# A hybrid attention and convolution layer followed by product-key experts

A Trainium2 kernel in Tile, and a series of changes to it. Each change is traced through the code, then its result is given.

The kernel normalises 512 tokens of width 2048, projects them, runs a gated 31-tap convolution beside sliding-window attention, and adds the output projection to the residual in `x1`. A second norm feeds eight product-key heads, which pick 16 experts each; the first 352 tokens are then served by a dense sweep over all experts and the other 160 by indirect row gathers. Weights arrive in the order of `specs`: `stream` loads a unit by DMA, ScalarE and VectorE split it into `w_hi` and `w_lo`, and `unit` hands units out with one loaded ahead, so that three TensorE products make up one full-precision product. Small pieces of work wait in two Python queues that `pump` and `drain` empty between matmuls. Tile derives the semaphores from the accesses of each tile, and tile slots and closed pools pass their bytes on only after the last access to the earlier tile.

## The inputs

The reference program's inputs, by name, type and shape:

~~~text
x: float32 [1, 512, 2048]
positions: int32 [1, 512]
norm1_g: float32 [2048]
w_in: float32 [2048, 3328]
b_in: float32 [3328]
conv_dw_w: float32 [31, 1024]
conv_dw_b: float32 [1024]
conv_ln_g: float32 [1024]
conv_ln_b: float32 [1024]
q_norm_g: float32 [64]
k_norm_g: float32 [64]
attn_sinks: float32 [16]
w_out: float32 [2048, 2048]
norm2_g: float32 [2048]
peer_w_q: float32 [2048, 2048]
peer_sub_keys: float32 [8, 2, 128, 128]
peer_u: float32 [16384, 2048]
peer_v: float32 [16384, 2048]
~~~

## The kernel

This version passes the check below. Parts that the changes do not touch are left out, as marked.

~~~python
import math
from collections import deque
from contextlib import ExitStack
import concourse.bass as bass
import concourse.tile as tile
from concourse import mybir
from concourse._compat import with_exitstack
FT = mybir.dt.float32
FR = mybir.dt.float32r
I32 = mybir.dt.int32
U32 = mybir.dt.uint32
AF = mybir.ActivationFunctionType
OP = mybir.AluOpType
AX = mybir.AxisListType
T, D = 512, 2048
KC = D // 128
NT = T // 128
TD = 352
TA = T - 128
NB = TA - TD
LANES = 128 // NB
SB = 128 // LANES
GT = 16
AHEAD = 9
START = 10
END = 250.0
PUMP = 5.4
CONV_K = 31
HD, NQ = 64, 16
NK, PH, TOPK = 128, 8, 16
EPS = 1e-6
NEG = -1e30
C_N1, C_N2, C_CB, C_LG, C_LB, C_BA, C_BG, C_CW = 0, 16, 32, 40, 48, 56, 64, 72
N_PAR = C_CW + 8 * CONV_K
R_B, R_SK, R_QG, R_KG = 0, 1280, 1296, 1360
N_ROW = 1424
TWO_PI = 2.0 * math.pi
INV_FREQ = [500000.0 ** (-(2.0 * j) / 16.0) for j in range(8)]
def turn_parts():
# ... lines 40 to 42 left out
    for _ in range(5):
# ... lines 44 to 47 left out
        part = Fraction(n) / Fraction(2) ** e
        parts.append(float(part))
        left -= part
    return parts
@with_exitstack
def hymba_layer(ctx: ExitStack, tc: tile.TileContext, xT, pos, par, row, wi, wo, wq, sk, ut, un, vt, vn,
                out_t, out_r, dbg=None):
    nc = tc.nc
    PS = bass.MemoryType.PSUM
    dbg = dbg or {}
    def dump(name, ap):
        if name in dbg:
            nc.sync.dma_start(dbg[name], ap)
    const = ctx.enter_context(tc.tile_pool(name="const", bufs=1))
    ring = ctx.enter_context(tc.tile_pool(name="ring", bufs=1))
    dram = ctx.enter_context(tc.tile_pool(name="dram", bufs=1, space=bass.MemoryType.DRAM))
    mm = ctx.enter_context(tc.tile_pool(name="mm", bufs=4, space=PS))
    aux = ctx.enter_context(tc.tile_pool(name="aux", bufs=4, space=PS))
    def aux_bank(shape, name):
        return aux.tile(shape, FT, name=name, tag="aux")
    queues = (deque(), deque())
    def later(cost, fn, *a, low=False):
        queues[low].append((cost, fn, a))
    credit = [0.0]
    def pump(us):
        credit[0] = min(credit[0] + us, us)
        for q in queues:
            while q and credit[0] > 0:
                cost, fn, a = q.popleft()
                fn(*a)
                credit[0] -= cost
    def drain(low=True):
        for q in queues[:1 + low]:
            while q:
                _, fn, a = q.popleft()
                fn(*a)
    specs = []
    order = [8, 9, 0, 10, 1, 11, 2, 12, 3, 4, 5, 6, 7]
    for g in order:
        specs += [wi[g, u] for u in range(4)]
    for h in (1, 0):
        for g in range(8):
            specs += [wo[g, 2 * h + u] for u in range(2)]
    for g in range(8):
        specs += [wq[g, u] for u in range(4)]
    def sweep(group):
        return [ut[e, u] for e in range(8 * group, 8 * group + 8) for u in range(2)]
    def fold(group):
        return [vt[group, s, u] for s in range(8) for u in range(2)]
    for g in range(AHEAD):
        specs += sweep(g)
    for g in range(AHEAD, 16):
        specs += sweep(g) + fold(g)
    for g in range(AHEAD):
        specs += fold(g)
    es_raw = ExitStack()
    raws = [(es_raw.enter_context(tc.tile_pool(name="raw0", bufs=1, side="right")), 2)]
    units, nxt = {}, [0, 0]
    def stream(upto):
        while nxt[0] < min(upto, len(specs)):
            i = nxt[0]
            nxt[0] += 1
            raw = raws[-1][0].tile([128, 1024], FT, name="w_raw", bufs=raws[-1][1])
            with tc.high_priority(offset=400 if i >= 4 else 0):
                nc.sync.dma_start(raw, specs[i])
            hi = ring.tile([128, 1024], FR, name="w_hi", bufs=3)
            lo = ring.tile([128, 1024], FR, name="w_lo", bufs=3)
            with tc.high_priority(offset=400):
                nc.scalar.activation(hi, raw, AF.Copy)
                nc.vector.tensor_tensor(lo, raw, hi.bitcast(FT), op=OP.subtract)
            units[i] = (hi, lo)
    def unit(ahead=1):
        i = nxt[1]
        nxt[1] += 1
        stream(i + 1 + ahead)
        return units.pop(i)
    P = const.tile([128, N_PAR], FT, name="par")
    nc.scalar.dma_start(P, par)
    posi = const.tile([128, NT], I32, name="posi")
    nc.scalar.dma_start(posi, pos)
    iof = const.tile([128, 128], FT, name="iof")
    nc.gpsimd.iota(iof, pattern=[[1, 128]], base=0, channel_multiplier=0, allow_small_or_imprecise_dtypes=True)
    dif = const.tile([128, 128], FT, name="dif")
    nc.gpsimd.iota(dif, pattern=[[1, 128]], base=0, channel_multiplier=-1, allow_small_or_imprecise_dtypes=True)
    ident = const.tile([128, 128], FT, name="ident")
    nc.vector.tensor_scalar(ident, dif, 0.0, None, op0=OP.is_equal)
    ones = const.tile([128, 128], FT, name="ones")
    nc.vector.memset(ones, 1.0)
    epsc = const.tile([128, 1], FT, name="epsc")
    nc.vector.memset(epsc, EPS)
    rstd = const.tile([128, T], FT, name="rstd")
    rrow = const.tile([128, NT], FT, name="rrow")
    def par_col(base, c):
        return P[:, base + c:base + c + 1]
    def inv_sqrt(dst, src, scale):
        nc.scalar.activation(dst, src, AF.Sqrt, bias=epsc, scale=scale)
        nc.vector.reciprocal(dst, dst)
    def split(hi, lo, src):
        nc.scalar.activation(hi, src, AF.Copy)
        nc.vector.tensor_tensor(lo, src, hi.bitcast(FT), op=OP.subtract)
    es_mix = ExitStack()
    mixpool = es_mix.enter_context(tc.tile_pool(name="mix", bufs=1, side="right"))
    mix_c = mixpool.tile([128, 8, T], FT, name="mix_c")
    es_a = ExitStack()
    pa_ = es_a.enter_context(tc.tile_pool(name="pa", bufs=1, side="right"))
    es_ma = ExitStack()
    mixpool = es_ma.enter_context(tc.tile_pool(name="mixa", bufs=1, side="right"))
    R = mixpool.tile([128, N_ROW], FT, name="rows")
    cosb = mixpool.tile([128, NT, 8], FT, name="cosb")
    sinb = mixpool.tile([128, NT, 8], FT, name="sinb")
    maskb = mixpool.tile([128, 256], FT, name="maskb")
    nc.vector.tensor_scalar(maskb[:, :128], dif, 0.0, NEG, op0=OP.is_le, op1=OP.mult)
    nc.vector.tensor_scalar(maskb[:, 128:], dif, 0.0, NEG, op0=OP.is_gt, op1=OP.mult)
    def rotary_table():
        MAGIC = 12582912.0
        with tc.tile_pool(name="rot", bufs=1) as rp:
            def t(name):
                return rp.tile([128, NT, 8], FT, name=name)
            posf = rp.tile([128, NT], FT, name="posf")
# ... lines 167 to 174 left out
            def to_half(v, magic=MAGIC):
                nc.vector.tensor_scalar(q, v, magic, magic, op0=OP.add, op1=OP.subtract)
                nc.vector.tensor_tensor(v, v, q, op=OP.subtract)
            terms = []
            for i, c in enumerate(turn_parts()):
                terms.append((a1, c))
                if i < 4:
                    terms.append((a2, c))
            nc.vector.memset(f, 0.0)
            for a, c in reversed(terms):
# ... lines 185 to 189 left out
            LIM = 0.49999997
# ... lines 191 to 195 left out
    mix_a = mixpool.tile([128, 8, T], FT, name="mix_a")
    es_xg = ExitStack()
    xgp = es_xg.enter_context(tc.tile_pool(name="xg", bufs=1, side="right"))
    xh = xgp.tile([128, KC, T], FR, name="xh")
    xl = xgp.tile([128, KC, T], FR, name="xl")
    es_x = ExitStack()
    px = es_x.enter_context(tc.tile_pool(name="px", bufs=1, side="right"))
    ssq = px.tile([128, T], FT, name="ssq", bufs=1)
    for c in range(KC):
        if c % 4 == 0:
            stream(c // 4 + 1)
        xr = px.tile([128, T], FT, name="xr", bufs=4)
# ... lines 208 to 213 left out
        else:
            sq = px.tile([128, T], FT, name="sq", bufs=2)
            nc.scalar.activation(sq, xr, AF.Square)
            nc.vector.tensor_tensor(ssq, ssq, sq, op=OP.add)
    warm_t = const.tile([128, 1], FT, name="warm")
    def warm(func, src):
        nc.scalar.activation(warm_t, src, func)
    def stat(dst, src, scale, rows, after=None):
        src = src if isinstance(src, (list, tuple)) else [src]
        ps = aux_bank([128, NT], "rowstat")
        for t in range(NT):
            for i, a in enumerate(src):
                nc.tensor.matmul(ps[:, t:t + 1], a[:, t * 128:(t + 1) * 128], ones[:a.shape[0], :1],
                                 start=i == 0, stop=i == len(src) - 1)
        inv_sqrt(rows, ps, scale)
        if after is not None:
            warm(after, rows[:, :1])
        pb = aux_bank([128, T], "stat")
        for t in range(NT):
            nc.tensor.matmul(pb[:, t * 128:(t + 1) * 128], rows[:, t:t + 1].to_broadcast([128, 128]), ident,
                             start=True, stop=True)
        if dst is not None:
            nc.scalar.activation(dst, pb, AF.Copy)
        return pb
# ... lines 238 to 242 left out
    def conv_chunk(c, h):
        first = [True]
        def tap(k):
            w = par_col(C_CW, c * CONV_K + k)
            if k == 0:
                nc.vector.tensor_scalar(mix_c[:, c], h[:, :T], w, par_col(C_CB, c), op0=OP.mult, op1=OP.add)
            else:
                nc.vector.scalar_tensor_tensor(mix_c[:, c], h[:, k:k + T], w, mix_c[:, c], op0=OP.mult, op1=OP.add)
        for k in range(CONV_K):
            later(0.66, tap, k, low=True)
    at = ctx.enter_context(ExitStack())
    ap_ = at.enter_context(tc.tile_pool(name="at", bufs=1, side="right"))
    kT = ap_.tile([128, 2, 2, T], FR, name="kT")
    vh = ap_.tile([128, NT, 2, 128], FR, name="vh")
    vl = ap_.tile([128, NT, 2, 128], FR, name="vl")
    def row_group(nb):
        banks = [mm.tile([128, 2, 256], FT, name="mm") for _ in range(2)]
# ... lines 260 to 273 left out
        qr = ap_.tile([128, NT, 4, HD], FT, name="qr", bufs=1)
# ... lines 275 to 280 left out
    def norm_rot(qr, nh, gcol):
        q = qr[:, :, :nh]
        n = NT * nh
        sq = ap_.tile([128, NT, 4, HD], FT, name="qsq", tag="sm", bufs=2)
        ss = ap_.tile([128, NT, 4], FT, name="qss", bufs=1)
# ... lines 286 to 294 left out
        tmp = ap_.tile([128, 4, NT, 4, 8], FT, name="rtmp", bufs=1)
# ... lines 296 to 302 left out
    def do_kv(qr):
# ... lines 304 to 309 left out
        kd = ap_.tile([128, 2, NT, 2, 2, HD], FR, name="kd", tag="qd", bufs=1)
# ... lines 311 to 320 left out
    def do_q(g, qr):
        st = {}
        def prep():
            norm_rot(qr, 4, R_QG)
            qd = ap_.tile([128, NT, 4, 2, HD], FR, name="qd", tag="qd", bufs=1)
            nc.scalar.activation(qd[:, :, :, 0], qr, AF.Copy)
            nc.vector.tensor_tensor(qd[:, :, :, 1], qr, qd[:, :, :, 0].bitcast(FT), op=OP.subtract)
            st["qd"] = qd
            st["qT"] = ap_.tile([128, 4, T], FR, name="qT", bufs=1)
        def trans(h):
            ps = aux_bank([128, T], "qtr")
            for t in range(NT):
                nc.tensor.transpose(ps[:, t * 128:t * 128 + 128],
                                    st["qd"][:, t, h].rearrange("p a d -> p (a d)").bitcast(FT), ident)
            nc.scalar.activation(st["qT"][:, h], ps, AF.Copy)
        def scores(n):
            qT = st["qT"]
            lo = 128 if n == 0 else 0
            sm = ap_.tile([128, 4, 256], FT, name="sm", tag="sm", bufs=2)
            mx = ap_.tile([128, 6, 4], FT, name="mx", bufs=2)
# ... lines 341 to 351 left out
        def soft(n):
# ... lines 353 to 358 left out
            for h in range(4):
                nc.scalar.activation(sm[:, h, lo:], sm[:, h, lo:], AF.Exp, bias=mx[:, 2, h:h + 1],
                                     accum_out=mx[:, 4, h:h + 1])
            nc.vector.tensor_tensor(mx[:, 5], mx[:, 4], mx[:, 3], op=OP.add)
            nc.vector.reciprocal(mx[:, 5], mx[:, 5])
            for h in range(4):
                nc.scalar.activation(sm[:, h, lo:], sm[:, h, lo:], AF.Copy, scale=mx[:, 5, h:h + 1])
        def pv(n):
            sm, mx, lo = st.pop(n)
            parts = []
            for s in range(lo // 128, 2):
# ... lines 370 to 372 left out
                ph = ap_.tile([128, 4, 128], FR, name="ph", bufs=2)
                pl = ap_.tile([128, 4, 128], FR, name="pl", bufs=2)
                split(ph, pl, ps)
                parts.append((n - 1 + s, ph, pl))
            o = aux_bank([128, 2, 128], "pv")
            todo = []
# ... lines 379 to 382 left out
            for i, (a, b) in enumerate(todo):
                nc.tensor.matmul(o, a, b, start=i == 0, stop=i == len(todo) - 1)
            nc.scalar.activation(mix_a[:, 2 * g:2 * g + 2, n * 128:n * 128 + 128], o, AF.Copy)
        later(3.5, prep)
# ... lines 387 to 394 left out
    def q_group(g):
        do_q(g, row_group(1 + g))
    lnp = {}
    def ln_add(c):
        if c == 1:
            lnp["s1"] = lnpool.tile([128, T], FT, name="s1")
            nc.vector.tensor_tensor(lnp["s1"], mix_c[:, 0], mix_c[:, 1], op=OP.add)
        elif c:
            nc.vector.tensor_tensor(lnp["s1"], lnp["s1"], mix_c[:, c], op=OP.add)
    def ln_mean():
        ps = aux_bank([128, T], "lnmu")
        nc.tensor.matmul(ps, ones, lnp["s1"], start=True, stop=True)
        lnp["mu"] = lnpool.tile([128, T], FT, name="mu")
        nc.scalar.activation(lnp["mu"], ps, AF.Copy, scale=1.0 / 1024.0)
    def ln_sub(c):
        nc.vector.tensor_tensor(mix_c[:, c], mix_c[:, c], lnp["mu"], op=OP.subtract)
        if c == 0:
            lnp["ss"] = lnpool.tile([128, T], FT, name="lnss")
            nc.scalar.activation(lnp["ss"], mix_c[:, c], AF.Square)
        else:
            sq = lnpool.tile([128, T], FT, name="lnsq", tag="sq2", bufs=2)
            nc.scalar.activation(sq, mix_c[:, c], AF.Square)
            nc.vector.tensor_tensor(lnp["ss"], lnp["ss"], sq, op=OP.add)
    def ln_stat():
        warm(AF.Sqrt, lnp["ss"][:, :1])
        lnp["r"] = stat(None, lnp["ss"], 1.0 / 1024.0, rrow, after=AF.Silu)
    def ln_out(c):
        nc.vector.tensor_tensor(mix_c[:, c], mix_c[:, c], lnp["r"], op=OP.mult)
        nc.scalar.activation(mix_c[:, c], mix_c[:, c], AF.Silu, scale=par_col(C_LG, c), bias=par_col(C_LB, c))
        split(mh[:, c], ml[:, c], mix_c[:, c])
    def glu_group(g):
        banks = [mm.tile([128, T], FT, name="mm") for _ in range(2)]
# ... lines 427 to 436 left out
        ta = pa_.tile([128, T], FT, name="ta", bufs=1)
        tg = pa_.tile([128, T], FT, name="tg", bufs=1)
        nc.vector.tensor_tensor(tg, banks[1], rstd, op=OP.mult)
        nc.vector.tensor_tensor(ta, banks[0], rstd, op=OP.mult)
        nc.scalar.activation(tg, tg, AF.Sigmoid, bias=par_col(C_BG, g))
        h = pa_.tile([128, CONV_K - 1 + T], FT, name="h", bufs=2)
        nc.gpsimd.memset(h[:, :CONV_K - 1], 0.0)
        nc.vector.scalar_tensor_tensor(h[:, CONV_K - 1:], ta, par_col(C_BA, g), tg, op0=OP.add, op1=OP.mult)
        conv_chunk(g, h)
    qr = row_group(0)
    later(9.0, do_kv, qr)
    for n in order[1:]:
        if n > 8:
            q_group(n - 9)
        else:
            glu_group(n)
    drain(low=False)
    at.close()
    dump("mix_a", mix_a)
    es_xg.close()
    gat = ctx.enter_context(tc.tile_pool(name="gat", bufs=1))
    rawp = ctx.enter_context(tc.tile_pool(name="rawp", bufs=1))
    es_x1 = ExitStack()
    x1p = es_x1.enter_context(tc.tile_pool(name="x1p", bufs=1))
    x1 = x1p.tile([128, KC, T], FT, name="x1")
    es_lm = ExitStack()
    lm = es_lm.enter_context(tc.tile_pool(name="lm", bufs=1))
    mah = lm.tile([128, 8, T], FR, name="mah")
    mal = lm.tile([128, 8, T], FR, name="mal")
# ... lines 466 to 469 left out
    mp = es_m.enter_context(tc.tile_pool(name="mp", bufs=1, side="right"))
    mh = mp.tile([128, 8, T], FR, name="mh")
    ml = mp.tile([128, 8, T], FR, name="ml")
    lnpool = mp
    def urgent(fn, *a):
        with tc.high_priority(offset=200):
            fn(*a)
    for c in range(8):
# ... lines 478 to 482 left out
    ssq2 = mp.tile([128, T], FT, name="ssq2")
    def attn_half(c, bank):
        nc.scalar.activation(x1[:, c], bank, AF.Copy)
    def conv_half(c, bank):
        xr = mp.tile([128, T], FT, name="xr2", bufs=2)
        nc.sync.dma_start(xr, xT[c])
        if c < KC - 2:
            nc.vector.tensor_tensor(xr, bank, xr, op=OP.add)
            nc.vector.tensor_tensor(x1[:, c], x1[:, c], xr, op=OP.add)
        else:
            nc.vector.tensor_tensor(x1[:, c], x1[:, c], xr, op=OP.add)
            nc.vector.tensor_tensor(x1[:, c], bank, x1[:, c], op=OP.add)
        if c == 0:
            nc.scalar.activation(ssq2, x1[:, c], AF.Square)
        elif c == KC - 1:
            warm(AF.Sqrt, ssq2[:, :1])
            lnp["sq"] = mp.tile([128, T], FT, name="sq2", tag="sq2", bufs=2)
            nc.scalar.activation(lnp["sq"], x1[:, c], AF.Square)
        else:
            sq = mp.tile([128, T], FT, name="sq2", tag="sq2", bufs=2)
            nc.scalar.activation(sq, x1[:, c], AF.Square)
            nc.vector.tensor_tensor(ssq2, ssq2, sq, op=OP.add)
    def half_product(ah, al, evac, us):
        for g in range(8):
            banks = [mm.tile([128, T], FT, name="mm") for _ in range(2)]
            for u in range(2):
                hi, lo = unit()
                for kc in range(4):
                    k = 4 * u + kc
                    for j in range(2):
                        s = slice(kc * 256 + j * 128, kc * 256 + j * 128 + 128)
                        nc.tensor.matmul(banks[j], hi[:, s], ah[:, k], start=k == 0, stop=False)
                        nc.tensor.matmul(banks[j], hi[:, s], al[:, k], start=False, stop=False)
                        nc.tensor.matmul(banks[j], lo[:, s], ah[:, k], start=False, stop=k == 7)
                pump(us)
            for j in range(2):
                evac(2 * g + j, banks[j])
# ... lines 520 to 522 left out
    for c in range(8):
        ln_out(c)
    dump("mix_c", mix_c)
    raws.append((rawp, 4))
    half_product(mh, ml, conv_half, 0.0)
    dump("x1", x1)
    yrow = gat.tile([128, D], FT, name="yrow", bufs=1)
    YB = dram.tile([NB, D], FT, name="YB")
    XB = dram.tile([NB, D], FT, name="XB")
    YA = dram.tile([128, D], FT, name="YA")
    def y_init(c4):
        ps = aux_bank([128, 512], "yrow")
        for c in range(4):
            nc.tensor.transpose(ps[:, c * 128:c * 128 + 128], x1[:, 4 * c4 + c, TA:], ident)
        nc.scalar.activation(yrow[:, c4 * 512:c4 * 512 + 512], ps, AF.Copy)
    for c4 in range(3):
        y_init(c4)
    stat(rstd, [ssq2, lnp["sq"]], 1.0 / D, rrow)
    y_init(3)
    nc.scalar.dma_start(YA, yrow)
    es_m.close()
    es_a.close()
    es_mix.close()
    es_raw.close()
    xnp = ctx.enter_context(ExitStack())
    np_ = xnp.enter_context(tc.tile_pool(name="xn", bufs=1, side="right"))
    nh = np_.tile([128, KC, T], FR, name="nh")
    nl = np_.tile([128, KC, T], FR, name="nl")
    es_e = ExitStack()
    eg = es_e.enter_context(tc.tile_pool(name="eg", bufs=1, side="right"))
    E1 = eg.tile([128, NT, PH, TOPK], FT, name="E1")
    E2 = eg.tile([128, NT, PH, TOPK], FT, name="E2")
    GA = eg.tile([128, NT, PH, TOPK], FT, name="GA")
    GA3 = gat.tile([128, 128], FT, name="GA3")
    idx = gat.tile([128, 128], I32, name="idx")
    xrow = gat.tile([128, D], FT, name="xrow", bufs=1)
    GB3 = gat.tile([128, SB], FT, name="GB3")
    idxb = gat.tile([128, SB], I32, name="idxb")
    tkp = ctx.enter_context(ExitStack())
    kp = tkp.enter_context(tc.tile_pool(name="tk", bufs=1, side="right"))
    es_t = ExitStack()
    xtp = es_t.enter_context(tc.tile_pool(name="xtp", bufs=1, side="right"))
    for c4 in range(4):
        ps = aux_bank([128, 512], "xrow")
        pb = aux_bank([128, 512], "xrowb")
        py = aux_bank([128, 512], "yrowb")
        for c in range(4 * c4, 4 * c4 + 4):
            tmp = xtp.tile([128, T], FT, name="xn", bufs=2)
            nc.vector.scalar_tensor_tensor(tmp, x1[:, c], par_col(C_N2, c), rstd, op0=OP.mult, op1=OP.mult)
            split(nh[:, c], nl[:, c], tmp)
            nc.tensor.transpose(ps[:, (c % 4) * 128:(c % 4) * 128 + 128], tmp[:, TA:], ident)
            nc.tensor.transpose(pb[:, (c % 4) * 128:(c % 4) * 128 + 128], tmp[:, TA - 128:TA], ident)
            nc.tensor.transpose(py[:, (c % 4) * 128:(c % 4) * 128 + 128], x1[:, c, TA - 128:TA], ident)
        nc.scalar.activation(xrow[:, c4 * 512:c4 * 512 + 512], ps, AF.Copy)
        for src, to in ((pb, XB), (py, YB)):
            xb = xtp.tile([128, 512], FT, name="xb", bufs=1)
            nc.scalar.activation(xb[128 - NB:], src[128 - NB:], AF.Copy)
            nc.scalar.dma_start(to[:, c4 * 512:c4 * 512 + 512], xb[128 - NB:])
    X1 = [dram.tile([128, TD], FT, name=f"X{c}") for c in range(KC)]
    for c in range(KC):
        nc.scalar.dma_start(X1[c], x1[:, c, :TD])
    es_x1.close()
    es_t.close()
    es_q = ExitStack()
    wqp = es_q.enter_context(tc.tile_pool(name="wqp", bufs=1, side="right"))
    hs = {}
    def top16(vals, inds, src, work):
        nc.vector.max(vals[:, 0:8], src)
        nc.vector.max_index(inds[:, 0:8], vals[:, 0:8], src)
        nc.vector.match_replace(work, vals[:, 0:8], src, -3.0e38)
        nc.vector.max(vals[:, 8:16], work)
        nc.vector.max_index(inds[:, 8:16], vals[:, 8:16], work)
    def head_sub(h, qh, ql, kh, kl):
        vv = kp.tile([128, NT, 2, 16], FT, name="vv", bufs=8)
        ii = kp.tile([128, NT, 2, 16], U32, name="ii", bufs=8)
        hs[h] = {"vv": vv, "ii": ii}
        hs[h]["sub"] = []
        st = kp.tile([128, 2, T], FT, name="subT", bufs=1)
# ... lines 601 to 606 left out
        for tp in range(2):
# ... lines 608 to 612 left out
            sub = kp.tile([128, 2, 2, 128], FT, name="sub", bufs=4)
            nc.scalar.activation(sub, ps, AF.Copy)
            hs[h]["sub"].append(sub)
    def first16(h, t):
        d = hs[h]
        for p in range(2):
            w = kp.tile([128, 128], FT, name="tkw", bufs=2)
            top16(d["vv"][:, t, p], d["ii"][:, t, p], d["sub"][t // 2][:, t % 2, p], w)
    def cands(h):
        d = hs[h]
        vv, ii = d["vv"], d["ii"]
        cand = kp.tile([128, NT, 112], FT, name="cand", bufs=2)
# ... lines 625 to 631 left out
        d["val"] = kp.tile([128, NT, 16], FT, name="val", bufs=2)
        d["ci"] = kp.tile([128, NT, 16], U32, name="ci", bufs=2)
        d["if"] = kp.tile([128, NT, 2, 16], FT, name="iif", bufs=2)
        nc.vector.tensor_copy(d["if"], ii)
    def second16(h, t):
        d = hs[h]
        w = kp.tile([128, 112], FT, name="tkw2", bufs=2)
        top16(d["val"][:, t], d["ci"][:, t], d["cand"][:, t], w)
    def gates(h):
        d = hs[h]
        val = d["val"]
        sm = kp.tile([128, NT], FT, name="gsum", bufs=2)
        e = kp.tile([128, NT, 16], FT, name="gexp", bufs=2)
# ... lines 645 to 650 left out
        it = kp.tile([128, 4, NT, 16], U32, name="dec_i", bufs=1)
        ft = kp.tile([128, 5, NT, 16], FT, name="dec_f", bufs=1)
# ... lines 653 to 666 left out
    def decode(h, half):
        d = hs[h]
        src = d["rc"][:, 2 * half]
        oh = kp.tile([128, NT, 16, 16], FT, name="dec_oh", bufs=1)
        nc.vector.tensor_tensor(oh, iof[:, None, None, 0:16].to_broadcast([128, NT, 16, 16]),
                                src[:, :, :, None].to_broadcast([128, NT, 16, 16]), op=OP.is_equal)
        nc.vector.tensor_tensor(oh, oh, d["if"][:, :, half, None, :].to_broadcast([128, NT, 16, 16]), op=OP.mult)
        dst = (E1, E2)[half]
        nc.vector.tensor_reduce(dst[:, :, h], oh, axis=AX.X, op=OP.add)
    def head_idx(h):
        s = slice(h * 16, h * 16 + 16)
        nc.vector.scalar_tensor_tensor(idx[:, s], E1[:, 3, h], 128.0, E2[:, 3, h], op0=OP.mult, op1=OP.add)
        nc.vector.tensor_copy(GA3[:, s], GA[:, 3, h])
    def head_topk(h):
        for t in range(NT):
            later(2.1, first16, h, t)
        later(0.8, cands, h, low=True)
        for t in range(NT):
            later(1.0, second16, h, t, low=True)
        later(2.5, gates, h, low=True)
        later(3.3, decode, h, 0, low=True)
        later(3.3, decode, h, 1, low=True)
        later(0.2, head_idx, h, low=True)
    def lane_lists():
        ps_ = slice(128 - NB, 128)
        ib = kp.tile([128, 128], I32, name="ib")
        e1 = E1[ps_, 2].rearrange("p h k -> p (h k)")
        e2 = E2[ps_, 2].rearrange("p h k -> p (h k)")
        ga = GA[ps_, 2].rearrange("p h k -> p (h k)")
        nc.vector.scalar_tensor_tensor(ib[ps_], e1, 128.0, e2, op0=OP.mult, op1=OP.add)
        for l in range(LANES):
            nc.scalar.dma_start(idxb[l * NB:l * NB + NB], ib[ps_, l * SB:l * SB + SB])
            nc.scalar.dma_start(GB3[l * NB:l * NB + NB], ga[:, l * SB:l * SB + SB])
    for h in range(PH):
        kr = wqp.tile([128, 2, 128], FT, name="kr", bufs=2)
        nc.sync.dma_start(kr, sk[h])
        kh = wqp.tile([128, 2, 128], FR, name="kh", bufs=2)
        kl = wqp.tile([128, 2, 128], FR, name="kl", bufs=2)
        split(kh, kl, kr)
        banks = [mm.tile([128, T], FT, name="mm") for _ in range(2)]
# ... lines 707 to 716 left out
        qh = wqp.tile([128, 2, T], FR, name="qhh", bufs=1)
        ql = wqp.tile([128, 2, T], FR, name="qhl", bufs=1)
# ... lines 719 to 725 left out
    H = [dram.tile([128, 4, TD], FT, name=f"H{i}") for i in range(32)]
    NCH = TD // GT
    G = dram.tile([16, 128, NCH, 8, GT], FT, name="G")
    pu = ctx.enter_context(tc.tile_pool(name="pu", bufs=1))
    h3 = gat.tile([128, 128 + SB], FT, name="h3")
    rows = {"x": xrow, "y": None}
    STEPS = 2 * (128 + SB)
    def gather(src, k, after):
        if done[0] % 3 < 2:
            g = pu.tile([128, D], FT, name="grow", bufs=2)
        else:
            g = gat.tile([128, D], FT, name="yrow" if src is un else "xrow", bufs=1)
        at = idx[:, k:k + 1] if k < 128 else idxb[:, k - 128:k - 127]
        i = nc.gpsimd.indirect_dma_start(out=g, out_offset=None, in_=src,
                                         in_offset=bass.IndirectOffsetOnAxis(ap=at, axis=0))
        if after is not None:
            tc.add_manual_dep(i.ins, after.ins.name,
                              mybir.DependencyInfo(mybir.DependencyClass.NoSync, mybir.DependencyReason.DATA),
                              reason="spreads the gathers over the dense sweep")
        return g
    def gather_step(n, after):
        k = n % (128 + SB)
        if n < 128 + SB:
            if k == 128:
                rows["x"] = gat.tile([128, D], FT, name="xrow", bufs=1)
                for l in range(LANES):
                    nc.scalar.dma_start(rows["x"][l * NB:l * NB + NB], XB)
            g = gather(un, k, after)
            nc.vector.scalar_tensor_tensor(g, g, 1.0, rows["x"], op0=OP.mult, op1=OP.mult, accum_out=h3[:, k:k + 1])
            if k % 16 == 15:
                s = slice(k - 15, k + 1)
                w = GA3[:, s] if k < 128 else GB3[:, k - 143:k - 127]
                nc.scalar.activation(h3[:, s], h3[:, s], AF.Gelu)
                nc.vector.tensor_tensor(h3[:, s], h3[:, s], w, op=OP.mult)
        else:
            if k == 0:
                rows["y"] = gat.tile([128, D], FT, name="yrow", bufs=1)
                nc.scalar.dma_start(rows["y"], YA)
            if k == 128:
                nc.scalar.dma_start(out_r[NB:], rows["y"])
                rows["y"] = gat.tile([128, D], FT, name="yrow", bufs=1)
                nc.gpsimd.memset(rows["y"], 0.0)
                nc.scalar.dma_start(rows["y"][:NB], YB)
            y = rows["y"]
            g = gather(vn, k, after)
            nc.vector.scalar_tensor_tensor(y, g, h3[:, k:k + 1], y, op0=OP.mult, op1=OP.add)
    done = [0]
    def gather_until(n, after):
        while done[0] < min(n, STEPS):
            gather_step(done[0], after)
            done[0] += 1
    es_g = ExitStack()
    gpl = []
    def open_gates():
        tkp.close()
        pg = es_g.enter_context(tc.tile_pool(name="pg", bufs=1, side="right"))
        gpl.append(pg)
        gpl.append(pg.tile([128, 3, TD], FT, name="kt"))
    def transposes(t):
        pg, kt = gpl
        n = min(128, TD - t * 128)
        for i, src in enumerate((E1, E2, GA)):
            ps = aux_bank([128, 128], "ktr")
            nc.tensor.transpose(ps, src[:, t].rearrange("p h k -> p (h k)"), ident)
            nc.scalar.activation(kt[:, i, t * 128:t * 128 + n], ps[:, :n], AF.Copy)
    gt = {}
    def dense_gates(q):
        pg, kt = gpl
        c, part = divmod(q, GT // 4)
        if part == 0:
            gt[c] = pg.tile([128, 128, GT], FT, name="gt", bufs=2)
        oh = pg.tile([128, 2, 4, 128], FT, name="oh", bufs=2)
        og = pg.tile([128, 4, 128], FT, name="og", bufs=2)
# ... lines 799 to 801 left out
        for i in range(4):
            nc.scalar.activation(og[:, i], oh[:, 0, i], AF.Copy, scale=kt[:, 2, 4 * q + i:4 * q + i + 1])
        with tc.high_priority(offset=150):
            ps = aux_bank([128, 4, 128], "gps")
            for i in range(4):
                nc.tensor.matmul(ps[:, i], oh[:, 1, i], og[:, i], start=True, stop=True, skip_group_check=True)
            nc.scalar.activation(gt[c][:, :, 4 * part:4 * part + 4].rearrange("p e t -> p t e"), ps, AF.Copy)
        if part == GT // 4 - 1:
            nc.scalar.dma_start(G[:, :, c].rearrange("g p e t -> p g (e t)"),
                                gt.pop(c).rearrange("p (g e) t -> p g (e t)", e=8))
    later(0.0, open_gates, low=True)
    for t in range(3):
# ... lines 814 to 817 left out
    def step(first, us):
        tick[0] += 1
        if tick[0] > START:
            gather_until(int((tick[0] - START) * STEPS / (END - START)) + 1, first)
        pump(us)
    def expert_tile(e, out):
        bank = mm.tile([128, TD], FT, name="mm")
# ... lines 825 to 837 left out
    glp = es_gl.enter_context(tc.tile_pool(name="glp", bufs=1))
    for e in range(8 * AHEAD):
        if e % 4 == 0:
            gl = glp.tile([128, 4, TD], FT, name="gl", bufs=2)
# ... lines 842 to 849 left out
    mg = ctx.enter_context(tc.tile_pool(name="mg", bufs=1))
    acc = mg.tile([128, KC, TD], FT, name="acc")
    fresh = [True]
    def load_gates(g):
        Gb = mg.tile([128, NCH, 8, GT], FT, name="Gb", bufs=1)
        nc.sync.dma_start(Gb, G[g])
        return Gb
    def new_a(pool):
        return tuple(pool.tile([128, 8, TD], FR, name=n, bufs=1) for n in ("ah", "al"))
    def gated(h, Gb, a, e):
        v = h.rearrange("p (c t) -> p c t", t=GT)
        nc.vector.tensor_tensor(v, v, Gb[:, :, e, :], op=OP.mult)
        split(a[0][:, e], a[1][:, e], h)
    def fold_group(a, us, last=False):
        ah, al = a
        for s in range(8):
            first = None
            banks = [mm.tile([128, TD], FT, name="mm") for _ in range(2)]
# ... lines 868 to 877 left out
            for j in range(2):
                c = 2 * s + j
                old = acc[:, c]
                if fresh[0]:
                    old = mg.tile([128, TD], FT, name="hv", bufs=2)
# ... lines 883 to 888 left out
    for g in range(AHEAD, 16):
        Gb = load_gates(g)
        a = new_a(mg)
        for e in range(8):
            h = mg.tile([128, TD], FT, name="hv", bufs=2)
# ... lines 894 to 896 left out
        if g == 15:
            xnp.close()
            pv_ = ctx.enter_context(tc.tile_pool(name="pv", bufs=1, side="right"))
            As = {}
            def prepare(n):
                Gb = load_gates(n)
                As[n] = new_a((pv_, mg)[n % 2])
                for i in range(2):
                    Hb = pv_.tile([128, 4, TD], FT, name="Hb", bufs=2)
                    nc.sync.dma_start(Hb, H[2 * n + i])
                    for e in range(4):
                        later(1.0, gated, Hb[:, e], Gb, As[n], 4 * i + e)
# ... lines 909 to 912 left out
    for g in range(AHEAD):
        drain()
        if g + 1 < AHEAD:
            prepare(g + 1)
        fold_group(As.pop(g), 1.2, last=g == AHEAD - 1)
    gather_until(STEPS, None)
    fold_s = mg.tile([128, LANES, NB], FT, name="fold_s")
    nc.vector.tensor_copy(fold_s[:, 0], ident[:, 0:NB])
    for l in range(1, LANES):
        nc.vector.tensor_tensor(fold_s[:, 0], fold_s[:, 0], ident[:, l * NB:l * NB + NB], op=OP.add)
    for l in range(1, LANES):
        nc.vector.tensor_copy(fold_s[:, l], fold_s[:, 0])
    yo = pu.tile([128, D], FT, name="grow", bufs=2)
    for c4 in range(4):
        ps = aux_bank([128, 512], "yo")
        cs = slice(c4 * 512, c4 * 512 + 512)
        nc.tensor.matmul(ps, fold_s.rearrange("p l n -> p (l n)"), rows["y"][:, cs], start=True, stop=True)
        nc.scalar.activation(yo[:NB, cs], ps[:NB], AF.Copy)
    nc.sync.dma_start(out_r[:NB], yo[:NB])
def layout(i):
    import numpy as np
    f = lambda a: np.ascontiguousarray(a)
    x = np.asarray(i["x"])[0]
    d = {}
    d["xT"] = f(x.T.reshape(KC, 128, T))
    d["pos"] = f(np.asarray(i["positions"]).reshape(NT, 128).T)
    w_in, b_in = np.asarray(i["w_in"]), np.asarray(i["b_in"])
    cols = lambda v, n: np.asarray(v).reshape(n, 128).T
    d["par"] = f(np.concatenate([
        cols(i["norm1_g"], 16), cols(i["norm2_g"], 16), cols(i["conv_dw_b"], 8), cols(i["conv_ln_g"], 8),
        cols(i["conv_ln_b"], 8), cols(b_in[:1024], 8), cols(b_in[1024:2048], 8),
        np.asarray(i["conv_dw_w"]).reshape(CONV_K, 8, 128).transpose(2, 1, 0).reshape(128, 8 * CONV_K)], axis=1))
    heads = [h for g in range(4) for h in (2 * g, 2 * g + 1, 8 + 2 * g, 9 + 2 * g)]
    qcols = [c for h in heads for c in range(2048 + 64 * h, 2048 + 64 * h + 64)]
# ... lines 947 to 950 left out
    def tiles(w, n):
        return f(w.reshape(4, 4, 128, n, 256).transpose(3, 0, 2, 1, 4).reshape(n, 4, 128, 1024))
    d["wi"] = tiles(w_in[:, order], 13)
    w_out = np.asarray(i["w_out"])
    rows = list(range(1024)) + [1024 + 64 * h + j for c in range(8) for h in (c, 8 + c) for j in range(64)]
    d["wo"] = tiles(w_out[rows], 8)
    d["wq"] = tiles(np.asarray(i["peer_w_q"]), 8)
    d["sk"] = f(np.asarray(i["peer_sub_keys"]).transpose(0, 3, 1, 2))
    u, v = np.asarray(i["peer_u"]), np.asarray(i["peer_v"])
    d["ut"] = f(u.reshape(128, 128, 2, 8, 128).transpose(0, 2, 4, 3, 1).reshape(128, 2, 128, 1024))
    d["un"] = f(u)
    d["vt"] = f(v.reshape(16, 2, 4, 128, 8, 256).transpose(0, 4, 1, 3, 2, 5).reshape(16, 8, 2, 128, 1024))
    d["vn"] = f(v)
    return d
def kernel(**inputs):
    import numpy as np
    import concourse.bacc as bacc
    from concourse.bass_utils import run_bass_kernel_spmd
    nc = bacc.Bacc("TRN2", target_bir_lowering=False, num_devices=1)
    arrays = layout(inputs)
    args = [nc.dram_tensor(n, a.shape, mybir.dt.from_np(a.dtype), kind="ExternalInput").ap()
            for n, a in arrays.items()]
    out_t = nc.dram_tensor("out_t", (KC, 128, TD), FT, kind="ExternalOutput").ap()
    out_r = nc.dram_tensor("out_r", (T - TD, D), FT, kind="ExternalOutput").ap()
    with tile.TileContext(nc, schedule_with_timeline_sim=True) as tc:
        hymba_layer(tc, *args, out_t, out_r)
    r = run_bass_kernel_spmd(nc, [arrays], core_ids=[0]).results[0]
    y = np.concatenate([np.asarray(r["out_t"]).reshape(D, TD).T, np.asarray(r["out_r"])], axis=0)
    return np.ascontiguousarray(y)[None]
~~~

## The check

Each version is built for the chip and then run in the instruction-level simulator with its race detector on. The run must end, and the outputs must be finite and agree with the reference within bounds. A version can fail by a data race (a PSUM bank conflict among them), a semaphore race, a deadlock, NaN or inf, wrong values, a read of memory that it has not written, or a refusal by the build. The simulator fills memory that was never written with NaN and refuses most reads of bytes that still belong to an earlier tile. Tile gives a tile its slot at its first write; tiles of one tag take their slots in the order in which the code first writes them, while other ready work may be reordered; a deadlock over slots is found when the kernel is built.

## Change 1, to the kernel above

~~~diff
--- before.py
+++ after.py
@@ -25,6 +25,7 @@
 START = 10
 END = 250.0
 PUMP = 5.4
+N_SMALL = 116
 CONV_K = 31
 HD, NQ = 64, 16
 NK, PH, TOPK = 128, 8, 16
@@ -91,9 +92,9 @@
     for g in range(8):
         specs += [wq[g, u] for u in range(4)]
     def sweep(group):
-        return [ut[e, u] for e in range(8 * group, 8 * group + 8) for u in range(2)]
+        return [ut[e] for e in range(8 * group, 8 * group + 8) for _ in range(2)]
     def fold(group):
-        return [vt[group, s, u] for s in range(8) for u in range(2)]
+        return [vt[group, s] for s in range(8) for _ in range(2)]
     for g in range(AHEAD):
         specs += sweep(g)
     for g in range(AHEAD, 16):
@@ -103,13 +104,28 @@
     es_raw = ExitStack()
     raws = [(es_raw.enter_context(tc.tile_pool(name="raw0", bufs=1, side="right")), 2)]
     units, nxt = {}, [0, 0]
+    pair = [None]
     def stream(upto):
         while nxt[0] < min(upto, len(specs)):
             i = nxt[0]
             nxt[0] += 1
-            raw = raws[-1][0].tile([128, 1024], FT, name="w_raw", bufs=raws[-1][1])
-            with tc.high_priority(offset=400 if i >= 4 else 0):
-                nc.sync.dma_start(raw, specs[i])
+            if len(raws) == 1 or (pair[0] is None and i % 2):
+                raw = raws[0][0].tile([128, 1024], FT, name="w_raw", bufs=raws[0][1])
+                with tc.high_priority(offset=400 if i >= 4 else 0):
+                    nc.sync.dma_start(raw, specs[i])
+            else:
+                if i % 2 == 0:
+                    if i >= N_SMALL and i // 2 % 3 == 2:
+                        pair[0] = raws[2].tile([128, 2, 1024], FT, name="w_raw", bufs=1)
+                    else:
+                        pair[0] = raws[1][0].tile([128, 2, 1024], FT, name="w_raw", bufs=raws[1][1])
+                    with tc.high_priority(offset=400):
+                        if i < N_SMALL:
+                            for u in range(2):
+                                nc.sync.dma_start(pair[0][:, u], specs[i + u])
+                        else:
+                            nc.sync.dma_start(pair[0].rearrange("p u c -> p (u c)"), specs[i])
+                raw = pair[0][:, i % 2]
             hi = ring.tile([128, 1024], FR, name="w_hi", bufs=3)
             lo = ring.tile([128, 1024], FR, name="w_lo", bufs=3)
             with tc.high_priority(offset=400):
@@ -135,7 +151,6 @@
     nc.vector.memset(ones, 1.0)
     epsc = const.tile([128, 1], FT, name="epsc")
     nc.vector.memset(epsc, EPS)
-    rstd = const.tile([128, T], FT, name="rstd")
     rrow = const.tile([128, NT], FT, name="rrow")
     def par_col(base, c):
         return P[:, base + c:base + c + 1]
@@ -150,6 +165,7 @@
     mix_c = mixpool.tile([128, 8, T], FT, name="mix_c")
     es_a = ExitStack()
     pa_ = es_a.enter_context(tc.tile_pool(name="pa", bufs=1, side="right"))
+    rstd = pa_.tile([128, T], FT, name="rstd")
     es_ma = ExitStack()
     mixpool = es_ma.enter_context(tc.tile_pool(name="mixa", bufs=1, side="right"))
     R = mixpool.tile([128, N_ROW], FT, name="rows")
@@ -397,7 +413,7 @@
     lnp = {}
     def ln_add(c):
         if c == 1:
-            lnp["s1"] = lnpool.tile([128, T], FT, name="s1")
+            lnp["s1"] = lnpool.tile([128, T], FT, name="s1", tag="lns", bufs=1)
             nc.vector.tensor_tensor(lnp["s1"], mix_c[:, 0], mix_c[:, 1], op=OP.add)
         elif c:
             nc.vector.tensor_tensor(lnp["s1"], lnp["s1"], mix_c[:, c], op=OP.add)
@@ -409,7 +425,7 @@
     def ln_sub(c):
         nc.vector.tensor_tensor(mix_c[:, c], mix_c[:, c], lnp["mu"], op=OP.subtract)
         if c == 0:
-            lnp["ss"] = lnpool.tile([128, T], FT, name="lnss")
+            lnp["ss"] = lnpool.tile([128, T], FT, name="lnss", tag="lns", bufs=1)
             nc.scalar.activation(lnp["ss"], mix_c[:, c], AF.Square)
         else:
             sq = lnpool.tile([128, T], FT, name="lnsq", tag="sq2", bufs=2)
@@ -459,6 +475,7 @@
     es_x1 = ExitStack()
     x1p = es_x1.enter_context(tc.tile_pool(name="x1p", bufs=1))
     x1 = x1p.tile([128, KC, T], FT, name="x1")
+    rstd2 = x1p.tile([128, T], FT, name="rstd2")
     es_lm = ExitStack()
     lm = es_lm.enter_context(tc.tile_pool(name="lm", bufs=1))
     mah = lm.tile([128, 8, T], FR, name="mah")
@@ -523,7 +540,7 @@
     for c in range(8):
         ln_out(c)
     dump("mix_c", mix_c)
-    raws.append((rawp, 4))
+    raws.append((rawp, 2))
     half_product(mh, ml, conv_half, 0.0)
     dump("x1", x1)
     yrow = gat.tile([128, D], FT, name="yrow", bufs=1)
@@ -537,7 +554,7 @@
         nc.scalar.activation(yrow[:, c4 * 512:c4 * 512 + 512], ps, AF.Copy)
     for c4 in range(3):
         y_init(c4)
-    stat(rstd, [ssq2, lnp["sq"]], 1.0 / D, rrow)
+    stat(rstd2, [ssq2, lnp["sq"]], 1.0 / D, rrow)
     y_init(3)
     nc.scalar.dma_start(YA, yrow)
     es_m.close()
@@ -568,7 +585,7 @@
         py = aux_bank([128, 512], "yrowb")
         for c in range(4 * c4, 4 * c4 + 4):
             tmp = xtp.tile([128, T], FT, name="xn", bufs=2)
-            nc.vector.scalar_tensor_tensor(tmp, x1[:, c], par_col(C_N2, c), rstd, op0=OP.mult, op1=OP.mult)
+            nc.vector.scalar_tensor_tensor(tmp, x1[:, c], par_col(C_N2, c), rstd2, op0=OP.mult, op1=OP.mult)
             split(nh[:, c], nl[:, c], tmp)
             nc.tensor.transpose(ps[:, (c % 4) * 128:(c % 4) * 128 + 128], tmp[:, TA:], ident)
             nc.tensor.transpose(pb[:, (c % 4) * 128:(c % 4) * 128 + 128], tmp[:, TA - 128:TA], ident)
@@ -583,6 +600,7 @@
         nc.scalar.dma_start(X1[c], x1[:, c, :TD])
     es_x1.close()
     es_t.close()
+    raws.append(ctx.enter_context(tc.tile_pool(name="rawq", bufs=1)))
     es_q = ExitStack()
     wqp = es_q.enter_context(tc.tile_pool(name="wqp", bufs=1, side="right"))
     hs = {}
@@ -957,9 +975,9 @@
     d["wq"] = tiles(np.asarray(i["peer_w_q"]), 8)
     d["sk"] = f(np.asarray(i["peer_sub_keys"]).transpose(0, 3, 1, 2))
     u, v = np.asarray(i["peer_u"]), np.asarray(i["peer_v"])
-    d["ut"] = f(u.reshape(128, 128, 2, 8, 128).transpose(0, 2, 4, 3, 1).reshape(128, 2, 128, 1024))
+    d["ut"] = f(u.reshape(128, 128, 2, 8, 128).transpose(0, 4, 2, 3, 1).reshape(128, 128, 2048))
     d["un"] = f(u)
-    d["vt"] = f(v.reshape(16, 2, 4, 128, 8, 256).transpose(0, 4, 1, 3, 2, 5).reshape(16, 8, 2, 128, 1024))
+    d["vt"] = f(v.reshape(16, 2, 4, 128, 8, 256).transpose(0, 4, 3, 1, 2, 5).reshape(16, 8, 128, 2048))
     d["vn"] = f(v)
     return d
 def kernel(**inputs):
~~~

The change loads weight units in pairs, with one DMA for two units of ut or vt, adds the rawq pool, moves rstd to pa_, adds rstd2 in x1p, and shares tag lns. Two things are to be checked: whether each half of pair[0] holds its unit's data and raws[2] exists when stream first takes it, and whether s1's last read precedes the first write of lnss.

`specs` holds 52 `wi`, 32 `wo` and 32 `wq` units, 116 = `N_SMALL`, before `sweep`. `raws.append((rawp, 2))` comes after unit 67 was handed out and unit 68 loaded. Index 69 is odd with `pair[0]` still None, so it takes `raws[0]`; index 70 opens the first pair. Below 116, two DMAs fill `pair[0][:, u]` from `specs[i + u]`. From 116 on, one DMA copies rows of 2048 in which `u` is the slower index, as both new `transpose` calls give and `"p u c -> p (u c)"` expects. `half_product(mh, ml, conv_half, 0.0)` ends at unit 83 and takes `stream` up to index 84. `raws[2]` is first indexed at i = 118, since 59 % 3 is 2, and rawq is appended before the head loop. Each half holds its unit.

`ln_mean` multiplies `ones` by s1 and copies the bank to mu. `ln_sub(0)` subtracts mu from `mix_c[:, 0]`, and the Square of that result first writes lnss. That write depends on s1's matmul, so one lns slot suffices.

`rstd2` is written by `stat` and read by every `tmp` before `es_x1.close()`. With `tmp` on rstd2, no printed line reads rstd after `es_a.close()`, so nh and nl can take the bytes of `pa_`. A pair's slot is freed by the splits of units with lower indices, whose w_hi and w_lo slots are freed by matmuls of still earlier units, so the loads form no circle of waits.

Verdict: it passes the check.

Result: the version passed the check.

## Change 2, to the kernel above

~~~diff
--- before.py
+++ after.py
@@ -135,7 +135,6 @@
     nc.vector.memset(ones, 1.0)
     epsc = const.tile([128, 1], FT, name="epsc")
     nc.vector.memset(epsc, EPS)
-    rstd = const.tile([128, T], FT, name="rstd")
     rrow = const.tile([128, NT], FT, name="rrow")
     def par_col(base, c):
         return P[:, base + c:base + c + 1]
@@ -150,6 +149,7 @@
     mix_c = mixpool.tile([128, 8, T], FT, name="mix_c")
     es_a = ExitStack()
     pa_ = es_a.enter_context(tc.tile_pool(name="pa", bufs=1, side="right"))
+    rstd = pa_.tile([128, T], FT, name="rstd")
     es_ma = ExitStack()
     mixpool = es_ma.enter_context(tc.tile_pool(name="mixa", bufs=1, side="right"))
     R = mixpool.tile([128, N_ROW], FT, name="rows")
~~~

The change allocates rstd from pool pa_, which es_a closes, instead of from const. Two things are to be checked: whether pa_ with rstd added fits beside the other pools open on the right side, and whether every read of rstd, including that by the scalar_tensor_tensor that forms tmp for nh and nl, comes before es_a.close() releases its bytes.

`const` loses the 2 KiB of rstd and `pa_` gains them. `const` is open for the whole kernel, so while `pa_` is open the total is unchanged and the pools opened beside it keep their room.

`stat(rstd, [ssq2, lnp["sq"]], 1.0 / D, rrow)` writes rstd before `es_a.close()`, but the sixteen `scalar_tensor_tensor` instructions that form `tmp` read it afterwards. Its release waits for all of them. On the right side raw0 takes 8 KiB and mix_c 16 KiB, so `pa_` begins 24 KiB from the edge. Once these pools are closed, `np_` puts nh and nl, 32 KiB each, over the first 64 KiB, and rstd's bytes lie under one of the two.

`split(nh[:, c], nl[:, c], tmp)` therefore cannot finish for c = 0 until rstd is released. The tiles of c = 0 and c = 1 still have reads outstanding and keep the two slots of "xn". The instruction for c = 2 needs a third slot, and it is itself one of the reads that rstd's release awaits. The circle is closed; `stream`'s three w_hi and four w_raw slots fill behind it.

Verdict: it deadlocks.

Result: the version deadlocked.

~~~text
DeadlockException: Deadlock detected!
Tile w_hi_5496 (needed by I-5498, InstActivation from kernel.py::116) is waiting for a slot of tag 'w_hi' (without tag= or offset=, a tile's tag is its name) of pool 'ring' (bufs=3); all of that tag's slots are held by w_hi_5123, w_hi_5436, w_hi_5466.
Tile w_raw_5703 (needed by I-5704, InstDMACopy from kernel.py::112) is waiting for a slot of tag 'w_raw' (without tag= or offset=, a tile's tag is its name) of pool 'rawp' (bufs=4); all of that tag's slots are held by w_raw_5494, w_raw_5524, w_raw_5595, w_raw_5649.
Tile xn_5254 (needed by I-5255, InstTensorScalarPtr from kernel.py::571) is waiting for a slot of tag 'xn' (without tag= or offset=, a tile's tag is its name) of pool 'xtp' (bufs=2); all of that tag's slots are held by xn_5240, xn_5247.
[cut]
~~~

## Change 3, on top of change 1

~~~diff
--- before.py
+++ after.py
@@ -115,10 +115,7 @@
                     nc.sync.dma_start(raw, specs[i])
             else:
                 if i % 2 == 0:
-                    if i >= N_SMALL and i // 2 % 3 == 2:
-                        pair[0] = raws[2].tile([128, 2, 1024], FT, name="w_raw", bufs=1)
-                    else:
-                        pair[0] = raws[1][0].tile([128, 2, 1024], FT, name="w_raw", bufs=raws[1][1])
+                    pair[0] = raws[1][0].tile([128, 2, 1024], FT, name="w_raw", bufs=raws[1][1])
                     with tc.high_priority(offset=400):
                         if i < N_SMALL:
                             for u in range(2):
~~~

The change takes every paired w_raw tile from raws[1], the rawp pool with two slots, and no longer takes a third of them from raws[2]. Two things are to be checked: whether two rawp slots let stream's high-priority loads and the reads that fill w_hi and w_lo proceed without a cycle of waits, and whether the rawq pool can stay open with no tile in it.

A paired w_raw tile is filled by DMA at an even index and read by four instructions: the Copy into `hi` and the subtract into `lo` for each half. Pair p takes the slot of pair p - 2, so its DMA waits for the splits of units 2p - 4 and 2p - 3. Those splits need w_hi and w_lo slots, three of each, and unit i takes the slot of unit i - 3, which is free once that unit's matmuls have read it. `unit` streams one unit ahead, so when unit i + 1 is split, the matmuls of unit i - 2 already stand earlier in the code. Every wait thus points to a lower unit index, and no matmul needs a w_raw tile that is loaded later. Two slots give no cycle.

`stream` now indexes only the entries `raws[0]` and `raws[1]`, and tests `len(raws) == 1`. The rawq pool remains in the list and in `ctx`. No tile is requested from it, so it has no slot to wait for and no bytes that anything reads; leaving it open binds nothing.

Verdict: it passes the check.

Result: the version passed the check.

## Change 4, to the kernel above

~~~diff
--- before.py
+++ after.py
@@ -459,6 +459,7 @@
     es_x1 = ExitStack()
     x1p = es_x1.enter_context(tc.tile_pool(name="x1p", bufs=1))
     x1 = x1p.tile([128, KC, T], FT, name="x1")
+    rstd2 = x1p.tile([128, T], FT, name="rstd2")
     es_lm = ExitStack()
     lm = es_lm.enter_context(tc.tile_pool(name="lm", bufs=1))
     mah = lm.tile([128, 8, T], FR, name="mah")
@@ -523,7 +524,7 @@
     for c in range(8):
         ln_out(c)
     dump("mix_c", mix_c)
-    raws.append((rawp, 4))
+    raws.append((rawp, 2))
     half_product(mh, ml, conv_half, 0.0)
     dump("x1", x1)
     yrow = gat.tile([128, D], FT, name="yrow", bufs=1)
~~~

The change declares a tile rstd2 in x1p and lowers the w_raw slot count of rawp from four to two. Two things are to be checked: whether two w_raw slots let stream's loads and the reads into w_hi and w_lo proceed without a deadlock, and whether rstd2 is read nowhere unless something has written it.

From `half_product(mh, ml, conv_half, 0.0)` on, `stream` takes w_raw from rawp, 4 KiB per tile, now in two slots. Each tile has one DMA write and two reads, the Copy into `hi` and the subtract into `lo`. The DMA of unit i + 2 waits for the split of unit i. That split waits for the w_hi and w_lo slots of unit i - 3, freed by that unit's matmuls. `unit` calls `stream(i + 1 + ahead)` with one unit ahead, so the matmuls of unit i - 3 precede the split of unit i in the code. All waits run toward lower unit indices, and they cannot form a circle. raw0 already serves the earlier units with two slots and the same three w_hi and w_lo slots.

`rstd2` is a name that this diff introduces, and the diff holds only its `x1p.tile` line. Nothing writes it and nothing reads it. The second norm still goes through `stat(rstd, [ssq2, lnp["sq"]], 1.0 / D, rrow)`, and `tmp` is formed with rstd, which stays in `const` to the end. x1p grows by at most 2 KiB while rawp shrinks by 8 KiB.

Verdict: it passes the check.

Result: the version passed the check.

## Change 5, on top of change 4

~~~diff
--- before.py
+++ after.py
@@ -150,6 +150,7 @@
     mix_c = mixpool.tile([128, 8, T], FT, name="mix_c")
     es_a = ExitStack()
     pa_ = es_a.enter_context(tc.tile_pool(name="pa", bufs=1, side="right"))
+    rstd = pa_.tile([128, T], FT, name="rstd")
     es_ma = ExitStack()
     mixpool = es_ma.enter_context(tc.tile_pool(name="mixa", bufs=1, side="right"))
     R = mixpool.tile([128, N_ROW], FT, name="rows")
@@ -397,7 +398,7 @@
     lnp = {}
     def ln_add(c):
         if c == 1:
-            lnp["s1"] = lnpool.tile([128, T], FT, name="s1")
+            lnp["s1"] = lnpool.tile([128, T], FT, name="s1", tag="lns", bufs=1)
             nc.vector.tensor_tensor(lnp["s1"], mix_c[:, 0], mix_c[:, 1], op=OP.add)
         elif c:
             nc.vector.tensor_tensor(lnp["s1"], lnp["s1"], mix_c[:, c], op=OP.add)
@@ -409,7 +410,7 @@
     def ln_sub(c):
         nc.vector.tensor_tensor(mix_c[:, c], mix_c[:, c], lnp["mu"], op=OP.subtract)
         if c == 0:
-            lnp["ss"] = lnpool.tile([128, T], FT, name="lnss")
+            lnp["ss"] = lnpool.tile([128, T], FT, name="lnss", tag="lns", bufs=1)
             nc.scalar.activation(lnp["ss"], mix_c[:, c], AF.Square)
         else:
             sq = lnpool.tile([128, T], FT, name="lnsq", tag="sq2", bufs=2)
~~~

The change rebinds rstd to a new tile in pa_, leaving the const tile of that name in place, and puts s1 and lnss on one tag lns with bufs=1. Two things are to be checked: whether the matmul in ln_mean has read s1 before ln_sub(0) first writes lnss, and whether every read of rstd comes before es_a.close() releases pa_.

s1 is read by the matmul in `ln_mean`, whose bank becomes mu. `ln_sub(0)` subtracts mu from `mix_c[:, 0]`, and the Square of that result is the first write of lnss. The write depends on the matmul, so s1 can give up the single lns slot in time.

The name rstd now means the `pa_` tile. The `stat` call on ssq2 writes it before `es_a.close()`, but sixteen `scalar_tensor_tensor` instructions read it after, one for each `tmp`. Its release waits for all sixteen. raw0 (8 KiB) and mix_c (16 KiB) put `pa_` 24 KiB from the right edge, and the later nh and nl, 32 KiB each, cover the first 64 KiB. One of them needs rstd's bytes for its first write.

So `split(nh[:, c], nl[:, c], tmp)` cannot finish for c = 0. The "xn" tiles of c = 0 and c = 1 hold both slots. The instruction for c = 2 waits for a slot, and rstd's release waits for that instruction: a closed circle. `stream`'s three w_hi and two w_raw slots fill up behind it.

Verdict: it deadlocks.

Result: the version deadlocked.

~~~text
DeadlockException: Deadlock detected!
Tile w_hi_5498 (needed by I-5500, InstActivation from kernel.py::116) is waiting for a slot of tag 'w_hi' (without tag= or offset=, a tile's tag is its name) of pool 'ring' (bufs=3); all of that tag's slots are held by w_hi_5125, w_hi_5438, w_hi_5468.
Tile w_raw_5597 (needed by I-5598, InstDMACopy from kernel.py::112) is waiting for a slot of tag 'w_raw' (without tag= or offset=, a tile's tag is its name) of pool 'rawp' (bufs=2); all of that tag's slots are held by w_raw_5496, w_raw_5526.
Tile xn_5256 (needed by I-5257, InstTensorScalarPtr from kernel.py::573) is waiting for a slot of tag 'xn' (without tag= or offset=, a tile's tag is its name) of pool 'xtp' (bufs=2); all of that tag's slots are held by xn_5242, xn_5249.
[cut]
~~~
